# A change to a kernel

A Trainium2 kernel in raw Bass. Each change is traced through the code before it is run; then its result is given, and at the end why.

## The inputs

From the reference program:

~~~python
D_MODEL = 1024
BATCH = 1
SEQ = 512
DEPTH = 1
DEC_BATCH = 8
DEC_SEQ = 8
PAST_LEN = 4096
PAGE_SIZE = 128
MLA_HEADS = 16
QK_NOPE = 64
QK_ROPE = 32
QK_DIM = QK_NOPE + QK_ROPE
V_DIM = 64
Q_LORA = 384
KV_LORA = 256
ROPE_THETA = 10000.0
Q_BLOCK = 128
MLA_WIDTH = MLA_HEADS * V_DIM
SCALE = QK_DIM ** -0.5
RW_HEADS = 16
RW_HEAD = 64
RW_WIDTH = RW_HEADS * RW_HEAD
DECAY_LORA = 64
A_LORA = 64
N_SHIFT = 3 * RW_WIDTH + DECAY_LORA + A_LORA
RMS_EPS = 1e-6
GN_EPS = 64e-5
SPLITS = (Q_LORA, KV_LORA, QK_ROPE, MLA_WIDTH, N_SHIFT, RW_WIDTH, D_MODEL, D_MODEL)
N_IN = Q_LORA + KV_LORA + QK_ROPE + MLA_WIDTH + N_SHIFT + RW_WIDTH + 2 * D_MODEL
kernel_name = "mla_rwkv7_gated_hybrid_step"
~~~

The reference program's inputs, by name, type and shape:

~~~text
x_prompt: float32 [1, 512, 1024]
x_sample: float32 [8, 8, 1024]
c_prompt: float32 [1, 1024]
c_sample: float32 [8, 1024]
cache_kv: float32 [320, 128, 256]
cache_kpe: float32 [320, 128, 32]
cache_kinv: float32 [320, 128, 16]
state_wkv: float32 [8, 16, 64, 64]
state_shift: float32 [8, 3200]
page_table: int32 [8, 32]
w_ada: float32 [1024, 3072]
b_ada: float32 [3072]
g_norm: float32 [1024]
w_in: float32 [1024, 7968]
g_qa: float32 [384]
w_uq: float32 [384, 16, 96]
g_kva: float32 [256]
w_uk: float32 [256, 16, 64]
w_uv: float32 [256, 16, 64]
g_q: float32 [96]
g_k: float32 [96]
w_pa: float32 [1024, 1024]
mu_shift: float32 [3200]
w0: float32 [1024]
w_decay2: float32 [64, 1024]
a0: float32 [1024]
w_a2: float32 [64, 1024]
k_k: float32 [1024]
k_a: float32 [1024]
r_k: float32 [16, 64]
gn_g: float32 [1024]
gn_b: float32 [1024]
w_pb: float32 [1024, 1024]
w_out: float32 [1024, 1024]
~~~

## The kernel

This version passes the check below. Parts that the changes do not touch are left out, as marked.

~~~python
import itertools
import numpy as np
import concourse.bass as bass
from concourse import mybir
from contextlib import ExitStack
F32 = mybir.dt.float32
I32 = mybir.dt.int32
ALU = mybir.AluOpType
ACT = mybir.ActivationFunctionType
AX = mybir.AxisListType
P = 128
D = 1024
KT = D // P
SEQ = 512
PB = SEQ // P
NB = PB + 1
# ... lines 17 to 21 left out
NP = H // 2
NOPE, ROPE, QK = 64, 32, 96
VD = 64
QL, KL = 384, 256
# ... lines 26 to 46 left out
def front(nc, I, O, M):
    with ExitStack() as ctx:
        sb = lambda name, shape: ctx.enter_context(nc.sbuf_tensor("fr_" + name, shape, F32))
# ... lines 50 to 70 left out
        ssq, rt = sb("ssq", [P, NB, 4]), sb("rt", [P, NB, 2])
# ... lines 72 to 74 left out
        late = wl[:, :, :].rearrange("p k n -> p (k n)")
        kn, keys = late[:, 0:MW].rearrange("p (h d) -> p h d", d=NOPE), late[:, MW:MW + H * QK].rearrange("p (h d) -> p h d", d=QK)
        vs = late[:, MW + H * QK:3 * MW + H * QK].rearrange("p (a n) -> p a n", a=2)
# ... lines 78 to 100 left out
        M.set_, M.cnew_done, M.front_done, M.front_stored, M.kn_sb, M.qc_sb, M.gate_sb, M.gate_mm = set_, cnew_done, front_done, stored, kn_sb, qc_sb, gate_sb, gate_mm
# ... lines 102 to 166 left out
        M.last_store = last_store
# ... lines 168 to 332 left out
        def _(act):
# ... lines 334 to 366 left out
            def square_latents(ts, u):
# ... lines 368 to 378 left out
                nc.scalar.activation(rt[:, a:b, :], rt[:, a:b, :], ACT.Sqrt).then_inc(lat_rt, 1)
# ... lines 380 to 441 left out
        def _(dve):
# ... lines 443 to 446 left out
            def normalise_x(t):
                dve.wait_ge(x_rt, t + 1)
                v.reciprocal(rx[0:rows(t), t:t + 1], sx[0:rows(t), t, 1:2])
                dve.drain()
# ... lines 451 to 456 left out
            def conditioning():
# ... lines 458 to 461 left out
                dve.drain()
# ... lines 463 to 471 left out
            def modulate(c):
# ... lines 473 to 480 left out
                dve.drain()
# ... lines 482 to 486 left out
                dve.drain()
# ... lines 488 to 497 left out
            def latents(ts, u):
# ... lines 499 to 501 left out
                dve.drain()
                v.tensor_scalar(rt[:, a:b, :], ssq[:, a:b, 0:2], EPS, None, ALU.add).then_inc(lat_ms, 1)
                dve.wait_ge(lat_rt, u + 1)
                v.reciprocal(rt[:, a:b, :], rt[:, a:b, :])
                dve.drain()
                for t in ts:
                    r = RB[t // 2 % 2][:, (t % 2) * REST:(t % 2 + 1) * REST]
                    v.scalar_tensor_tensor(qan[:, t, :], L[t][:, 0:QL], rt[:, t, 0:1], gqa[:, :], ALU.mult, ALU.mult)
                    v.scalar_tensor_tensor(clat[:, t, 0:P], L[t][:, QL:512], rt[:, t, 1:2], gkva[:, 0:P], ALU.mult, ALU.mult)
                    v.scalar_tensor_tensor(clat[:, t, P:KL], r[:, 0:P], rt[:, t, 1:2], gkva[:, P:KL], ALU.mult, ALU.mult)
                    v.tensor_tensor(ka[:, t % 2, :], r[:, P:REST], ck[:, t, :], ALU.mult)
                    v.tensor_tensor(kb[:, t % 2, :], r[:, P:REST], sk[:, t, :], ALU.mult)
                    dve.drain()
                    turn(kpr[:, t, :], ka[:, t % 2, :], kb[:, t % 2, :]).then_inc(lat_n, 1)
            def turn_queries(t):
                v.tensor_tensor(ra[:, :, :], q[:, :, NOPE:QK], bc(cq[:, t, :], H, 1), ALU.mult)
                v.tensor_tensor(rb[:, :, :], q[:, :, NOPE:QK], bc(sq_[:, t, :], H, 1), ALU.mult)
                dve.drain()
                return turn(q[:, :, NOPE:QK], ra[:, :, :], rb[:, :, :])
            def norms(t):
# ... lines 522 to 524 left out
                dve.drain()
# ... lines 526 to 528 left out
                dve.drain()
                v.tensor_scalar(st[:, 1, :], st[:, 1, :], ssq[:, t, 3:4], None, ALU.add)
                dve.drain()
# ... lines 532 to 534 left out
                dve.drain()
# ... lines 536 to 542 left out
                else:
                    v.tensor_copy(M.kinvnew[:, :], st[0:SB, 1, :])
                    v.tensor_tensor(q[:, :, :], q[:, :, :], bc(st[:, 0, :], QK, 2), ALU.mult)
                    dve.drain()
                    turn_queries(t)
                    v.tensor_tensor(gq[:, 0:NOPE], gq[:, 0:NOPE], gk[:, 0:NOPE], ALU.mult)
                    dve.drain()
                    v.tensor_tensor(M.qg[0:SB, :, :], q[0:SB, :, 0:NOPE], bc(gq[0:SB, 0:NOPE], H, 1), ALU.mult)
                    v.tensor_copy(M.qpe[:, :, :], q[0:SB, :, NOPE:QK]).then_inc(k_done, 1)
            latents((0, 1), 0)
            latents((2, 3), 1)
            latents((4,), 2)
            for t in range(NB):
                norms(t)
            dve.wait_ge(gate_b_in, 16)
            dve.wait_ge(gate_sb, 2)
            v.tensor_tensor(M.gate[0:R, :], M.gate[0:R, :], gate_b[:, :], ALU.add).then_inc(front_done, 1)
def prompt(nc, I, M):
    with ExitStack() as ctx:
        sb = lambda name, shape: ctx.enter_context(nc.sbuf_tensor("pr_" + name, shape, F32))
        ps = lambda name: ctx.enter_context(nc.psum_tensor("pr_" + name, [P, 512], F32))
        sem = lambda name: nc.alloc_semaphore("p_" + name)
        qh = [sb(f"qh{i}", [QK, 2, SEQ]) for i in range(2)]
        kh = [sb(f"kh{i}", [QK, 2, SEQ]) for i in range(2)]
        vh = [sb(f"vh{i}", [P, PB, P]) for i in range(2)]
        tri, pair_rows = sb("tri", [P, P]), sb("pair_rows", [2 * PB, PB, P])
        mx, nmx, rs, ri, riT = sb("mx", [P, 8]), sb("nmx", [P, 8]), sb("rs", [P, 2, 8]), sb("ri", [P, 8]), sb("riT", [8, P])
        M.wuk, pb, pT = sb("wuk", [P, 2, MW]), sb("pb", [P, 2, SEQ]), sb("pT", [P, 4, SEQ])
        M.zraw = sb("zraw", [P, NP, USED])
        M.spare = pb[:, :, :].rearrange("p a t -> p (a t)")
        psS, psT, psO, psB = [ps(f"psS{i}") for i in range(3)], ps("psT"), ps("psO"), ps("psB")
        psZ = [ps("psZ0"), ps("psZ1")]
        NG = BD * PAGES // P
        listed = I["page_table"].rearrange("b n -> (b n)")
        page_of = ctx.enter_context(nc.sbuf_tensor("pr_page_of", [P, NG], I32))
        staged = M.pages[1][:, :, :, :].rearrange("p g c n -> p (g c n)")
        kpe_g, kinv_g = staged[:, 0:PS * ROPE], staged[:, PS * ROPE:PS * (ROPE + H)]
        pages_listed, gathered, gathered_out = sem("pages_listed"), sem("gathered"), sem("gathered_out")
        fixed_in, heads_in = sem("fixed_in"), [sem("heads_in0"), sem("heads_in1")]
        scores, maxed, exped, tr, tr_sb, pv, z_mm, z_tanh, z_sb, inv, inv_tr, inv_sb, spread, o_sb, gated = (
            sem(n) for n in ("scores", "maxed", "exped", "tr", "tr_sb", "pv", "z_mm", "z_tanh", "z_sb", "inv", "inv_tr", "inv_sb", "spread", "o_sb", "gated"))
        w_v = I["w_in"].rearrange("(k p) n -> p k n", p=P)
        NU = 2 * PB
        ALL = NP * NU
# ... lines 587 to 593 stand in the diff
            sp.wait_ge(M.kn_sb, 2 * NB)
            sp.dma_start(tri[:, :], I["tri"]).then_inc(fixed_in, 16)
            sp.dma_start(pair_rows[:, :, :], I["pair_rows"]).then_inc(fixed_in, 16)
            def load(hp):
                b = hp % 2
                for which, dst in ((0, qh[b]), (1, kh[b])):
                    sp.dma_start(dst[:, :, :], M.qk_dram[which, 2 * hp:2 * hp + 2, :, :].rearrange("h d t -> d h t")).then_inc(heads_in[b], 16)
                sp.dma_start(vh[b][:, :, :], M.v_dram[:, hp * P:(hp + 1) * P].rearrange("(b t) n -> t b n", t=P)).then_inc(heads_in[b], 16)
            load(0)
            load(1)
            M.last_store(sp)
            for hp in range(2, NP):
                sp.wait_ge(z_mm, 2 * (hp - 1))
                sp.dma_start(M.wz[hp % 2][:, :, :], w_v[:, :, C_ZA + hp * P:C_ZA + (hp + 1) * P]).then_inc(M.wz_in[hp % 2], 16)
                sp.wait_ge(pv, PB * (hp - 1))
                load(hp)
        @block.gpsimd
        def _(pool):
            pool.wait_ge(M.front_done, 1)
            pool.wait_ge(M.front_stored, 80)
            for a in range(NG):
                pool.dma_start(page_of[:, a:a + 1], listed[a * P:(a + 1) * P].rearrange("(p o) -> p o", o=1)).then_inc(pages_listed, 16)
            pool.dma_start(M.table[:, :], listed.rearrange("(a n) -> a n", a=1)).then_inc(pages_listed, 16)
            nc.gpsimd.memset(M.pages[0][:, :, :, KL:KL + 1], 1.0).then_inc(M.set_, 1)
            pool.wait_ge(pages_listed, 16 * (NG + 1))
            def heads_landed(hp):
                pool.wait_ge(heads_in[hp % 2], 48 * (hp // 2 + 1))
            for a in range(NG):
                if a > 0:
                    pool.wait_ge(gathered_out, 32 * a)
                    heads_landed(4)
                for dst, src in ((kpe_g, "cache_kpe"), (kinv_g, "cache_kinv")):
                    nc.gpsimd.indirect_dma_start(out=dst, out_offset=None, in_=I[src].rearrange("n p r -> n (p r)"),
                                                 in_offset=bass.IndirectOffsetOnAxis(ap=page_of[:, a:a + 1], axis=0)).then_inc(gathered, 16)
                if a == 0:
                    for g in range(G):
                        _load_group(pool, I, M, 0, g, M.pages_in[0][g])
                pool.wait_ge(gathered, 32 * (a + 1))
                heads_landed(3 + 2 * a)
                for src, dst in ((kpe_g, M.kpe_dram), (kinv_g, M.kinv_dram)):
                    rows = slice(a * P * QP, (a + 1) * P * QP)
                    pool.dma_start(dst[rows, :].rearrange("(n k) c -> n (k c)", k=QP), src).then_inc(gathered_out, 16)
            pool.dma_start(M.wuk[:, :, :], I["w_uk"].rearrange("(k p) h d -> p k (h d)", p=P)).then_inc(M.wuk_in, 16)
            pool.wait_ge(gathered_out, 32 * NG)
            nc.gpsimd.memset(M.pages[1][:, :, :, KL:KL + 1], 1.0).then_inc(M.set_, 1)
            _load_kpe(pool, M, 0, M.keys_in[0])
            for s in range(2):
                _load_kinv(pool, M, s, M.keys_in[s])
            for g in range(G):
                if g % 3 == 0:
                    heads_landed(min(6 + g // 3, NP - 1))
                _load_group(pool, I, M, 1, g, M.pages_in[1][g])
        @block.tensor
        def _(pe):
            def score(u):
                hp, qb, hh = u // NU, u % NU // 2, u % 2
                if u % NU == 0:
                    pe.wait_ge(heads_in[hp % 2], 48 * (hp // 2 + 1))
                if u >= 3:
                    pe.wait_ge(exped, u - 2)
                nc.tensor.matmul(psS[u % 3][:, 0:cols(u)], qh[hp % 2][:, hh, qb * P:(qb + 1) * P], kh[hp % 2][:, hh, 0:cols(u)],
                                 start=True, stop=True).then_inc(scores, 1)
            def gates(pieces):
                for m in pieces:
                    e, k = m // KT, m % KT
                    hp, h = e // 2, e % 2
                    if k == 0:
                        if h == 0:
                            pe.wait_ge(M.wz_in[hp % 2], 16 * (hp // 2 + 1))
                        if e >= 2:
                            pe.wait_ge(z_sb, e - 1)
# ... lines 665 to 670 stand in the diff
                    pe.wait_ge(tr_sb, u)
                for kb in range(cols(u) // P):
                    last = nc.tensor.transpose(psT[:, kb * P:(kb + 1) * P], pb[:, u % 2, kb * P:(kb + 1) * P], M.ident[:, :])
                last.then_inc(tr, 1)
            def values(n):
                hp, qb = n // PB, n % PB
                pe.wait_ge(tr_sb, 2 * n + 2)
                if qb == 0 and hp > 0:
                    pe.wait_ge(o_sb, hp)
                for kb in range(qb + 1):
                    for hh in range(2):
                        last = nc.tensor.matmul(psO[hh * VD:(hh + 1) * VD, qb * P:(qb + 1) * P], vh[hp % 2][:, kb, hh * VD:(hh + 1) * VD],
                                                pT[:, (2 * n + hh) % 4, kb * P:(kb + 1) * P], start=(kb == 0), stop=(kb == qb))
                last.then_inc(pv, 1)
            def inverse_rows(hp):
                pe.wait_ge(inv, hp + 1)
                if hp > 0:
                    pe.wait_ge(o_sb, hp)
                nc.tensor.transpose(psB[0:8, 0:P], ri[:, :], M.ident[:, :]).then_inc(inv_tr, 1)
            def inverse_spread(hp):
                pe.wait_ge(inv_sb, hp + 1)
                for qb in range(PB):
                    last = nc.tensor.matmul(psB[:, qb * P:(qb + 1) * P], pair_rows[:, qb, :], riT[:, :], start=True, stop=True)
                last.then_inc(spread, 1)
            pe.wait_ge(M.kn_sb, 2 * NB)
            pe.wait_ge(M.qc_sb, NB)
            gates(range(0, 10))
            pe.wait_ge(M.gate_sb, 2)
            pe.wait_ge(fixed_in, 32)
            score(0)
            score(1)
            gates(range(10, 2 * KT))
            for u in range(ALL + 1):
                hp, w = u // NU, u % NU
                if u + 2 < ALL:
                    score(u + 2)
# ... lines 707 to 713 stand in the diff
                    inverse_spread(hp - 1)
                if u < ALL:
                    transposes(u)
                if w == NU - 1:
                    inverse_rows(hp)
        @block.vector
        def _(dve):
            v = nc.vector
            dve.drain()
            dve.wait_ge(fixed_in, 32)
            def top(u):
                hp, qb, nk, c = u // NU, u % NU // 2, cols(u), u % 8
                h = 2 * hp + u % 2
                dve.wait_ge(scores, u + 1)
                v.tensor_tensor(psS[u % 3][:, qb * P:nk], psS[u % 3][:, qb * P:nk], tri[:, :], ALU.add)
                dve.drain()
                v.tensor_reduce(mx[:, c:c + 1], psS[u % 3][:, 0:nk], AX.X, ALU.max)
                dve.drain()
                v.scalar_tensor_tensor(nmx[:, c:c + 1], mx[:, c:c + 1], -1.0, M.qs[:, qb, h:h + 1], ALU.mult, ALU.mult).then_inc(maxed, 1)
            def inverses(hp):
                dve.wait_ge(exped, NU * (hp + 1))
                if hp > 0:
                    dve.wait_ge(inv_tr, hp)
                v.reciprocal(ri[:, :], rs[:, hp % 2, :]).then_inc(inv, 1)
            def inverses_to_sbuf(hp):
                dve.wait_ge(inv_tr, hp + 1)
                v.tensor_copy(riT[:, :], psB[0:8, 0:P]).then_inc(inv_sb, 1)
            def output(hp):
                dve.wait_ge(spread, hp + 1)
                dve.wait_ge(pv, PB * (hp + 1))
                v.tensor_copy(M.oaT[:, hp, 0:SEQ], psB[:, :])
# ... lines 745 to 750 stand in the diff
                dve.wait_ge(z_tanh, e + 1)
                if e % 2 == 0:
                    half = M.zraw[:, hp, 0:HT]
                    v.scalar_tensor_tensor(half, half, 1.0, psZ[0][:, 0:HT], ALU.add, ALU.mult).then_inc(z_sb, 1)
                else:
# ... lines 756 to 763 stand in the diff
                    top(u)
                hp, w = u // NU, u % NU
                if hp > 0:
                    if w == 0:
                        inverses(hp - 1)
                    if w == 1:
                        inverses_to_sbuf(hp - 1)
                    if w == 2:
                        if u >= ALL:
                            gates_of(u)
                        output(hp - 1)
                if u < ALL + 2:
                    gates_of(u)
        @block.scalar
        def _(act):
            def exponentials(u):
                hp, qb, c = u // NU, u % NU // 2, u % 8
                h = 2 * hp + u % 2
                act.wait_ge(maxed, u + 1)
                if u >= 2:
                    act.wait_ge(tr, u - 1)
                if c == 0 and hp >= 2:
                    act.wait_ge(inv, hp - 1)
                nc.scalar.activation(pb[:, u % 2, 0:cols(u)], psS[u % 3][:, 0:cols(u)], ACT.Exp, bias=nmx[:, c:c + 1], scale=M.qs[:, qb, h:h + 1],
                                     accum_out=rs[:, hp % 2, c:c + 1]).then_inc(exped, 1)
            def transposed_to_sbuf(u):
                act.wait_ge(tr, u + 1)
                if u >= 4:
                    act.wait_ge(pv, u // 2 - 1)
                nc.scalar.copy(pT[:, u % 4, 0:cols(u)], psT[:, 0:cols(u)]).then_inc(tr_sb, 1)
            def gates_tanh(e):
                act.wait_ge(z_mm, e + 1)
                nc.scalar.activation(M.zraw[:, e // 2, e % 2 * HT:(e % 2 + 1) * HT], psZ[e % 2][:, 0:HT], ACT.Tanh, scale=0.5).then_inc(z_tanh, 1)
            act.wait_ge(M.front_done, 1)
            act.wait_ge(M.cnew_done, 1)
            act.wait_ge(M.front_stored, 80)
            exponentials(0)
            exponentials(1)
            gates_tanh(0)
            gates_tanh(1)
            for u in range(ALL):
                transposed_to_sbuf(u)
                if u + 2 < ALL:
# ... lines 807 to 814 stand in the diff
        qpe4 = ctx.enter_context(nc.sbuf_tensor("ab_qpe4", [SB, H, P // ROPE, ROPE], F32))
        ukT = M.wuk[:, :, :]
# ... lines 817 to 823 stand in the diff
        def products(pe, rt):
            if rt == 0:
                pe.wait_ge(uk_sb, 1)
# ... lines 827 to 832 stand in the diff
            last.then_inc(mm, 1)
        def product_by_batch(e, copy, rt, odd):
            e.wait_ge(mm, 3 + rt)
            copy(M.qlT[:, rt, :, odd:H:2, :], product_banks[rt][odd][:, :].rearrange("p (h b t) -> p b h t", h=8, t=TD)).then_inc(ev, 1)
        M.absorb_products, M.product_by_batch, M.absorb_tr, M.uk_sb, M.absorb_ev = products, product_by_batch, tr, uk_sb, ev
        @block.tensor
        def _(pe):
            pe.wait_ge(M.exped, 2 * PB * NP)
            pe.wait_ge(M.tr_sb, 2 * PB * NP)
            pe.wait_ge(M.wuk_in, 16)
            for k in range(2):
# ... lines 844 to 856 stand in the diff
                last.then_inc(mm, 1)
        @block.scalar
        def _(act):
            nc.scalar.copy(qpe4[:, :, :, :], bc(M.qpe[:, :, :], P // ROPE, 2)).then_inc(act_sb, 1)
            quarters = M.to_quarters.rearrange("p (j b r) -> p j b r", j=P // ROPE, b=P // ROPE)
            nc.scalar.copy(quarters, bc(M.ident[:, :].rearrange("p (j r) -> p j r", r=ROPE), P // ROPE, 2))
            act.wait_ge(tr, 2)
            for n in range(2):
                nc.scalar.copy(ukT[:, 1, 512 * n:512 * n + 512], bank[2 + n][:, :])
            act.wait_ge(tr, 3)
            nc.scalar.copy(qgT[:, :, :], bank[6][:, :].rearrange("p (a t) -> p a t", t=SB)).then_inc(act_sb, 1)
            act.wait_ge(M.pv, PB * NP)
        @block.vector
        def _(dve):
            v = nc.vector
            v.memset(M.kpenewT[:, :], 0.0)
            dve.wait_ge(tr, 1)
            for n in range(2):
                last = v.tensor_copy(ukT[:, 0, 512 * n:512 * n + 512], bank[n][:, :])
            last.then_inc(uk_sb, 1)
            dve.drain()
            dve.wait_ge(tr, 3)
            v.tensor_copy(M.kpenewT[0:ROPE, 0:SB], bank[4][0:ROPE, 0:SB]).then_inc(tr_sb, 1)
            for half in range(2):
                dve.wait_ge(mm, half + 1)
                v.tensor_copy(M.qpT[:, :, 8 * half:8 * half + 8, :], half_bank[half][:, :].rearrange("p (h b t) -> p b h t", h=8, t=TD)).then_inc(ev, 1)
G, GP = 8, 4
ROW = H * TD
C1 = KL + 1
QP = P // GP
def _load_group(e, I, M, s, g, landed):
    for q in (0, 2, 1, 3) if g % 2 == 0 else (2, 0, 3, 1):
        at = s * PAGES + GP * g + q
        page = e.value_load(M.table[0:1, at:at + 1], min_val=0, max_val=M.n_phys - 1)
        src = I["cache_kv"][bass.ds(page, 1), :, :].rearrange("a (k c) n -> (a k) c n", c=GP)
        e.dma_start(M.pages[s % 2][q * QP:(q + 1) * QP, g, :, 0:KL], src).then_inc(landed, 16)
def _load_kpe(e, M, s, landed):
    rows = slice(s * G * P, (s + 1) * G * P)
# ... lines 895 to 898 left out
def sample(nc, I, M):
    with ExitStack() as ctx:
        sb = lambda name, shape: ctx.enter_context(nc.sbuf_tensor("sa_" + name, shape, F32))
        ps = lambda name: ctx.enter_context(nc.psum_tensor("sa_" + name, [P, 512], F32))
        sem = lambda name: nc.alloc_semaphore("s_" + name)
        PAIRS, LAG = G // 2, 5
        NCH = PAIRS + 1
        LOADS_SP, LOADS_POOL = (0, 2, 4, 6, 7), (1, 3, 5)
        NCB, ALL = KL // ROPE, PAIRS * BD
# ... lines 908 to 915 left out
        S = M.kpe[1][:, :, :].rearrange("p g c -> p (g c)")
# ... lines 917 to 930 left out
        M.last_sample = last
# ... lines 932 to 973 left out
            load_queries(1)
            sp.wait_ge(M.gated, NP)
            sp.dma_start(M.oa_dram[:, :, 0:SEQ], M.oaT[:, :, 0:SEQ]).then_inc(M.oa_stored, 16)
            for s in range(2, BD):
                sp.wait_ge(kT_sb, 2 * s)
                _load_kpe(sp, M, s, kpe_in)
                sp.wait_ge(weighted, G * (s - 1) + 2)
                _load_kinv(sp, M, s, kinv_in)
                load_queries(s)
                for g in LOADS_SP:
                    sp.wait_ge(pv, G * (s - 2) + g + 1)
                    _load_group(sp, I, M, s, g, pages_in[g])
            w_v = I["w_in"].rearrange("(k p) n -> p k n", p=P)
            free = lambda g: sp.wait_ge(pv, G * (BD - 2) + g + 1)
            free(0)
            for half, at in enumerate((S_WL, S_AL)):
                sp.dma_start(M.w_lora[:, :, 64 * half:64 * half + 64], w_v[:, :, C_SH + at:C_SH + at + 64]).then_inc(M.early_in, 16)
            free(2)
            _load_vectors(sp, I, M)
            sp.dma_start(M.head_mask, I["head_mask"]).then_inc(M.early_in, 16)
            sp.dma_start(M.seg, bc(I["segments"], P, 0)).then_inc(M.early_in, 16)
            free(5)
            for n in (1, 0, 2):
                at = C_SH + (S_R, S_K, S_V)[n]
                sp.dma_start(M.w_first[:, n, :, :], w_v[:, :, at:at + P]).then_inc(M.w_in[n], 16)
            free(6)
            sp.dma_start(M.w_first[:, 3, :, :], w_v[:, :, C_ZB:C_ZB + P]).then_inc(M.wz_next_in, 16)
            sp.wait_ge(exped, NCH * (BD - 1) + 1)
            w_uv = I["w_uv"].rearrange("(k p) h d -> p k (h d)", p=P)
            sp.dma_start(kT[:, :, :].rearrange("p g t -> p (g t)"), w_uv[:, 0, :]).then_inc(own_in, 16)
            sp.dma_start(wuv1[:, :], w_uv[:, 1, :]).then_inc(own_in, 16)
        @block.tensor
        def _(pe):
            def scores(i):
                n, k = i // PAIRS, i % PAIRS
                pe.wait_ge(cT_sb, i + 1)
                if k % 2 == 0:
# ... lines 1011 to 1016 stand in the diff
                    pe.wait_ge(copied, 2 * i)
                for b in range(GP):
                    rows = rows_of(b)
                    nc.tensor.matmul(psS[:, b, 0:2 * P], M.qpT[rows, n, :, :].rearrange("p h t -> p (h t)"), kT[rows, 2 * k:2 * k + 2, :].rearrange("p g t -> p (g t)"),
                                     start=True, stop=False)
                for a in range(NCB):
                    for b in range(GP):
                        rows = rows_of(b)
                        done = nc.tensor.matmul(psS[:, b, 0:2 * P], q4[n % 2][rows, a, :], cT(i)[rows, a, :], start=False, stop=(a == NCB - 1))
                done.then_inc(scored, 1)
            def scores_to_keys(i):
                for h in range(2):
                    pe.wait_ge(copied, 2 * i + h + 1)
                    if i > 0:
                        pe.wait_ge(weighted, weighted_by(i - 1, h))
                    for c in range(GP):
                        at = (h * GP + c) * P
                        done = nc.tensor.transpose(psT[h][:, c * P:(c + 1) * P], S[:, at:at + P], M.ident[:, :])
                    done.then_inc(turned, 1)
            def first_queries():
                pe.wait_ge(M.absorb_ev, 6)
                pe.wait_ge(M.o_sb, NP)
                for r in range(2):
                    for j in range(GP):
                        done = nc.tensor.matmul(psT[r][:, j * P:(j + 1) * P], M.to_quarters[:, j * P:(j + 1) * P], M.qlT[:, r, 0, :, :].rearrange("p h t -> p (h t)"), start=True, stop=True)
                    done.then_inc(turned, 1)
            def own_tokens(half):
                ns = slice(4 * half, 4 * half + 4)
                got = own_bank[half][0:SB, :]
                for r in range(2):
                    nc.tensor.matmul(got, M.cnewT[:, r, 0:SB], M.qlT[:, r, ns, :, :].rearrange("p n h t -> p (n h t)"), start=(r == 0), stop=False)
                nc.tensor.matmul(got, M.kpenewT[:, 0:SB], M.qpT[:, ns, :, :].rearrange("p n h t -> p (n h t)"), start=False, stop=True).then_inc(turned, 1)
            def top_to_rows(s):
                pe.wait_ge(topped, s + 1)
                if s >= 2:
                    pe.wait_ge(o_T, s - 1)
                nc.tensor.transpose(psM[:, 256:384], top1[:, :], M.ident[:, :]).then_inc(top_tr, 1)
            def top_to_columns(s):
                pe.wait_ge(top_row, s + 1)
                nc.tensor.transpose(psM[:, 384:512], topb[:, :], M.ident[:, :]).then_inc(top_bc, 1)
            def weights_times_latents(s, g):
                if g == 0 and s > 0:
                    pe.wait_ge(o_raw, s)
                if g == 0 and s < 2:
                    pe.wait_ge(M.set_, s + 2)
                pe.wait_ge(exped, NCH * s + g // 2 + 2)
                for c in range(GP):
                    done = nc.tensor.matmul(psO[:, 0:C1], STs[s % 2][:, GP * g + c, :], M.pages[s % 2][:, g, c, :], start=(g == 0 and c == 0), stop=False)
                if g == G - 1:
                    done = nc.tensor.matmul(psO[:, 0:C1], own_w[:, s % 2, :], M.cnew[:, :], start=False, stop=True)
                done.then_inc(pv, 1)
            def latents_to_columns(s):
                pe.wait_ge(o_sb, s + 1)
                pe.wait_ge(top_taken, min(s + 2, BD))
                if s > 0:
                    pe.wait_ge(o_T, s)
# ... lines 1073 to 1080 stand in the diff
                n, k = i // PAIRS, i % PAIRS
                scores(i)
                if i < 2:
                    own_tokens(i)
                if i >= LAG:
                    weights_times_latents((i - LAG) // PAIRS, (i - LAG) % PAIRS * 2)
                if n >= 1 and k == 0:
                    top_to_rows(n - 1)
                if i >= LAG:
                    weights_times_latents((i - LAG) // PAIRS, (i - LAG) % PAIRS * 2 + 1)
                if n >= 2 and k == 2:
                    latents_to_columns(n - 2)
                scores_to_keys(i)
                if n >= 1 and k == 0:
                    top_to_columns(n - 1)
            def values_up():
                pe.wait_ge(o_T, BD)
                pe.wait_ge(own_in, 48)
                for h in range(H):
                    o = psT[0][VD * (h % 2):VD * (h % 2) + VD, (h // 2) * SB:(h // 2 + 1) * SB]
                    for r, wuv in enumerate((kT[:, :, :].rearrange("p g t -> p (g t)"), wuv1)):
                        done = nc.tensor.matmul(o, wuv[:, h * VD:(h + 1) * VD], olT[:, r, h, :], start=(r == 0), stop=(r == 1))
                done.then_inc(up, 1)
            last.weights_times_latents, last.top_to_rows, last.top_to_columns = weights_times_latents, top_to_rows, top_to_columns
            last.latents_to_columns, last.values_up = latents_to_columns, values_up
        @block.scalar
        def _(act):
            def scores_to_sbuf(i):
                act.wait_ge(scored, i + 1)
                got = psS[:, :, 0:2 * P].rearrange("q p (c j) -> q p c j", j=QP)
                for h in range(2):
                    if i > 0:
                        act.wait_ge(turned, turned_by(i - 1, h))
                    cs = slice(GP * h, GP * h + GP)
                    nc.scalar.copy(S.rearrange("q (c p j) -> q p c j", c=2 * GP, p=GP)[:, :, cs, :], got[:, :, cs, :]).then_inc(copied, 1)
            def exponentials(s, c):
                if c == 0:
                    act.wait_ge(centred, NCH * s + 1)
                    if s >= 2:
                        act.wait_ge(pv, G * (s - 1))
                    nc.scalar.activation(own_w[:, s % 2, :], ownS[:, s, :], ACT.Exp, scale=SCALE).then_inc(exped, 1)
                act.wait_ge(centred, NCH * s + c + 2)
                part = part_of(s, c)
                nc.scalar.activation(part, part, ACT.Exp, scale=SCALE).then_inc(exped, 1)
            def output_raw(s):
                act.wait_ge(pv, G * (s + 1))
                if s > 0:
                    act.wait_ge(o_sb, s)
                nc.scalar.copy(olr[:, :], psO[:, 0:C1]).then_inc(o_raw, 1)
            def output_to_sbuf(s):
                act.wait_ge(o_tr, s + 1)
# ... lines 1132 to 1139 stand in the diff
            for i in range(ALL):
                n, k = i // PAIRS, i % PAIRS
                if n >= 2 and k == 1:
                    output_raw(n - 2)
                if n >= 1 and k > 0:
                    exponentials(n - 1, (0, 0, 2, 3)[k])
                scores_to_sbuf(i)
                if n >= 1 and k == 1:
                    exponentials(n - 1, 1)
                if n >= 2 and k == 3:
                    output_to_sbuf(n - 2)
            last.exponentials, last.output_raw, last.output_to_sbuf = exponentials, output_raw, output_to_sbuf
        @block.vector
        def _(dve):
            v = nc.vector
            def latents_by_blocks(i):
                n, k = i // PAIRS, i % PAIRS
                for g in (2 * k, 2 * k + 1):
                    wait_pages(dve, n, g)
                if i == LAG:
                    dve.wait_ge(M.oa_stored, 16)
                if i >= 2:
                    dve.wait_ge(scored, i - 1)
                got = M.pages[n % 2][:, 2 * k:2 * k + 2, :, 0:KL].rearrange("p g c n -> p (g c) n").rearrange("p c (a i) -> p c a i", i=ROPE)
                v.transpose(cT(i).rearrange("p a (c j) -> p c a j", j=QP), got).then_inc(cT_sb, 1)
            def keys_by_blocks(n, half):
                if n == 0:
                    dve.wait_ge(M.keys_in[0], 32)
                else:
                    dve.wait_ge(kpe_in, 16 * n)
                    dve.wait_ge(scored, PAIRS * (n - 1) + 2 * half + 2)
                gs = slice(4 * half, 4 * half + 4)
                v.transpose(kT[:, gs, :].rearrange("p g t -> p (g t)"), M.kpe[0][:, gs, :].rearrange("p g t -> p (g t)")).then_inc(kT_sb, 1)
            def own_weighted(half):
                ns = slice(4 * half, 4 * half + 4)
                mine = ownS[:, ns, :].rearrange("k n (h t) -> k n h t", t=TD)
                dve.wait_ge(turned, 3 if half == 0 else turned_by(1, 0) - 1)
                v.tensor_tensor(mine, own_bank[half][0:SB, :].rearrange("k (n h t) -> k n h t", h=H, t=TD), bc(bc(M.kinvnew[:, :], TD, 2), 4, 1),
                                ALU.mult).then_inc(weighted, 1)
                dve.drain()
# ... lines 1180 to 1182 left out
            def weighted_scores(n, g):
# ... lines 1184 to 1191 left out
                    dve.wait_ge(pv, G * (n - 2) + g + 1)
                group = ST[:, GP * g:GP * g + GP, :].rearrange("p a (h t) -> p a h t", t=TD)
                ki = M.kinv[n % 2][:, g, :].rearrange("p (a h) -> p a h", h=H)
                v.tensor_tensor(group, psT[g % 2][:, :].rearrange("p (a h t) -> p a h t", h=H, t=TD), bc(ki, TD, 3), ALU.mult).then_inc(weighted, 1)
                flat = lambda k: ST[:, GP * k:GP * k + GP, :].rearrange("p a r -> p (a r)")
                if g > 0:
                    dve.drain()
                    v.tensor_tensor(top4[:, :], flat(0) if g == 1 else top4[:, :], flat(g), ALU.max)
                if g == G - 1:
                    dve.drain()
                    v.tensor_tensor(top4[0:SB, 0:ROW], top4[0:SB, 0:ROW], ownS[:, n, :], ALU.max)
                    dve.drain()
                    v.tensor_reduce(top1[:, :], top4[:, :].rearrange("p (a r) -> p r a", a=GP), AX.X, ALU.max).then_inc(topped, 1)
            def spread_top(s):
                dve.wait_ge(top_tr, s + 1)
                v.tensor_reduce(topr[:, :], psM[:, 256:384], AX.X, ALU.max)
                dve.drain()
                v.tensor_copy(topb[:, :], topr[:, 0:1].to_broadcast([ROW, P])).then_inc(top_row, 1)
                dve.wait_ge(top_bc, s + 1)
                v.tensor_copy(topB[:, :], psM[:, 384:512]).then_inc(top_taken, 1)
                dve.drain()
                v.tensor_tensor(ownS[:, s, :], ownS[:, s, :], topB[0:SB, :], ALU.subtract).then_inc(centred, 1)
            def centre(s, c):
                part = part_of(s, c)
                v.tensor_tensor(part, part, bc(topB[:, :], 2 * GP, 1), ALU.subtract).then_inc(centred, 1)
            def output(s):
                if s + 1 < BD:
                    dve.wait_ge(o_raw, s + 1)
                    got = olr
                else:
                    dve.wait_ge(pv, G * BD)
                    got = psO
                if s > 0:
                    dve.wait_ge(o_tr, s)
                v.reciprocal(ri[:, :], got[:, KL:C1])
                dve.drain()
                v.tensor_scalar(ol[:, :], got[:, 0:KL], ri[:, 0:1], None, ALU.mult).then_inc(o_sb, 1)
# ... lines 1229 to 1235 stand in the diff
            for i in range(ALL):
                n, k = i // PAIRS, i % PAIRS
                for g in range(2 if i > 0 else 0):
                    weighted_scores((i - 1) // PAIRS, (i - 1) % PAIRS * 2 + g)
                if 0 < i < ALL - 1:
                    latents_by_blocks(i + 1)
                if i == 1:
                    own_weighted(1)
                if n >= 1 and k == 0:
                    spread_top(n - 1)
                    centre(n - 1, 0)
                    keys_by_blocks(n, 1)
                if n >= 1 and k == 1:
                    centre(n - 1, 1)
                    centre(n - 1, 2)
                    if n >= 2:
                        output(n - 2)
                if n >= 1 and k == 2:
                    centre(n - 1, 3)
                if k == 3 and n + 1 < BD:
                    keys_by_blocks(n + 1, 0)
            for g in range(2):
                weighted_scores(BD - 1, G - 2 + g)
            def gate_samples():
                dve.wait_ge(up, 1)
                o = psT[0][:, :].rearrange("p (a t) -> p a t", t=SB)
                v.scalar_tensor_tensor(M.zas[:, :, :], M.zas[:, :, :], 0.5, o, ALU.mult, ALU.mult).then_inc(gated, 1)
            last.spread_top, last.centre, last.output, last.gate_samples = spread_top, centre, output, gate_samples
            last.chunks = PAIRS
V_MU, V_MULA, V_W0, V_A0, V_KK, V_KA, V_RK, V_GG, V_GB = 0, 24, 25, 33, 41, 49, 57, 65, 73
NVEC = 81
LEVELS, QB = (1, 2, 4, 8, 16), 32
USED = SEQ + SB
HT = USED // 2
EARLY_IN = 16 * (2 + 17 + 2)
def _load_vectors(sp, I, M):
    rows = lambda name, a, n: I[name][a:a + n * P].rearrange("(k p) -> k p", p=P)
# ... lines 1273 to 1284 left out
def rwkv(nc, I, O, M):
    with ExitStack() as ctx:
        sb = lambda name, shape: ctx.enter_context(nc.sbuf_tensor("rw_" + name, shape, F32))
# ... lines 1288 to 1294 left out
        M.see, M.lev = (ctx.enter_context(nc.sbuf_tensor(n, shape, I32)) for n, shape in (("see", [P, 2, 512]), ("lev", [P, len(LEVELS), QB])))
        s0p, ZRm = sb("s0p", [P, BD, P]), sb("ZRm", [P, BD * (P + TD)])
        XT0, W5, Phi = sb("XT0", [RH, 2 * PB, RH]), sb("W5", [P, 2 * PB, RH]), sb("Phi", [P, PB, RH])
        s_in, bkT, S = sb("s_in", [RH, BD, P]), sb("bkT", [P, 2, P]), sb("S", [P, PB + 1, P])
        bonus, M.ob = sb("bonus", [P, 2, USED]), sb("ob", [P, USED])
        o, om = sb("o", [P, NU, RH]), sb("om", [P, 2, NU])
        s_out, M.uvm = sb("s_out", [RH, BD, P]), sb("uvm", [P, BD, P])
# ... lines 1302 to 1310 left out
        bank = [ctx.enter_context(nc.psum_tensor(f"rw_bank{i}", [P, 512], F32)) for i in range(8)]
# ... lines 1312 to 1328 left out
        M.oa_in, M.sp_sb, M.sn_out, M.o_sb, M.o_read, M.z_sb, M.ob_sb = oa_in, sp_sb, sn_out, o_sb, o_read, z_sb, ob_sb
# ... lines 1330 to 1351 left out
        M.sn_stored = sn_stored
# ... lines 1353 to 1951 left out
        def _(act):
            a = nc.scalar
            vcol = lambda at: M.vec[:, at:at + 1]
            def gates(p):
                for h, cols in enumerate((F0, F1)):
                    for n, at in enumerate((V_W0, V_A0)):
                        act.wait_ge(lora_mm, 4 * p + 2 * h + n + 1)
                        if p and n == h == 0:
                            act.wait_ge(prepared, p)
                        b = bank[n if p else FIRST_LORA[2 * h + n]]
                        a.activation(sa[:, n, cols], b[:, 0:HT], ACT.Sigmoid, bias=vcol(at + p)).then_inc(sa_sb, 1)
# ... lines 1963 to 2112 left out
            gates(0)
# ... lines 2114 to 2124 left out
            for i in range(NP):
# ... lines 2126 to 2129 left out
                if more:
                    gates(p)
# ... lines 2132 to 2190 left out
        def _(dve):
            v = nc.vector
            tt, ts, stt = v.tensor_tensor, v.tensor_scalar, v.scalar_tensor_tensor
            dr = dve.drain
# ... lines 2195 to 2462 left out
def merge_buffers(nc, M):
    with ExitStack() as ctx:
# ... lines 2465 to 2468 left out
        M.obT, M.shrow, M.oa_back = at(0, KT, USED), at(4608, 3, P)[0:(KT + 1) * (1 + BD)], at(4992, KT, USED)
        M.w_last = at(15360, 2, KT, P)
        M.sums = [[at(n, KT // 2, P) for n in places] for places in ((9600, 10112, 10624), (12800, 13440, 17472), (11520, 12032, 14080))]
        M.gss, M.sel = at(14592, D // 2), at(15104, 2 * P)
        M.late_gates = at(17984, 10, USED)
        M.of_oa = at(23744, 4, KT // 2, HT)
        M.xb, M.xs, M.acc = [at(23744, D), at(24768, D)], at(25792, D // 2), at(26304, 2, 512)
        M.merge_bank = [ctx.enter_context(nc.psum_tensor(f"me_bank{i}", [P, 512], F32)) for i in range(8)]
def merge(nc, I, O, M):
    sem = lambda name: nc.alloc_semaphore("m_" + name)
    shrow, obT, oaT, xb, xs, acc = M.shrow, M.obT, M.oa_back, M.xb, M.xs, M.acc
    sel, gs, gss, bank, kept = M.sel, M.gs, M.gss, M.merge_bank, M.kept
    x_in, y_out = [sem("x_in0"), sem("x_in1"), sem("x_in2")], [sem(f"y_out{i}") for i in range(3)]
    M.branch_in, M.fixed_in, wo_in, sh_stored = sem("branch_in"), sem("fixed_in"), [sem("wo_in0"), sem("wo_in1")], sem("sh_stored")
# ... lines 2483 to 2496 left out
    gate_of = lambda m, j: M.sgf[:, 2 * j + m, :] if j < 3 else M.late_gates[:, 2 * (j - 3) + m, :]
# ... lines 2498 to 2504 left out
    through = {p: i + 1 for i, p in enumerate(PRODUCTS)}
# ... lines 2506 to 2564 left out
    def moving_sums(pool, kind):
# ... lines 2566 to 2569 left out
        pool.drain()
        q.tensor_tensor(t2, src[:, K2, F1], t1, ALU.subtract)
        pool.drain()
        q.tensor_tensor(t4, src[:, K2, F0], t2, ALU.subtract).then_inc(moved, 1)
    def stationary_sums(pool, u):
# ... lines 2575 to 2578 left out
        pool.drain()
        q.tensor_tensor(s2, s1, a1[:, K1, :], ALU.subtract)
        q.tensor_tensor(a2[:, K1, :], a1[:, K1, :], a2[:, K1, :], ALU.subtract)
        pool.drain()
# ... lines 2583 to 2725 left out
    def vector(dve):
# ... lines 2727 to 2732 left out
        def add(u, n):
# ... lines 2734 to 2746 left out
            dve.drain()
            v.tensor_tensor(mine[:, cols], mine[:, cols], term, ALU.mult).then_inc(added, 1)
            if kind == 2:
                dve.drain()
                merged(j + (n > 20), cols, n == 21)
        def direct(u):
# ... lines 2753 to 2756 left out
            if kind == 2:
                dve.drain()
# ... lines 2759 to 2772 left out
        for b in range(PB):
            for n in range(2):
# ... lines 2775 to 2782 left out
                dve.drain()
# ... lines 2784 to 2787 left out
        dve.drain()
        v.tensor_tensor(xs[:, :], xs[:, :], acc[:, 0, :], ALU.add).then_inc(y_sb, 1)
    M.merge = Shared()
    M.merge.sync, M.merge.shifts, M.merge.tensor, M.merge.scalar, M.merge.vector = sync, shifts, tensor, scalar, vector
    M.merge.gpsimd, M.merge.moving_sums, M.merge.stationary_sums, M.merge.early_loads = gpsimd, moving_sums, stationary_sums, early_loads
# ... lines 2793 to 2829 left out
    M = Shared()
    M.n_phys = I["cache_kv"].shape[0]
    M.v_dram = nc.dram_tensor("v_scratch", [SEQ, MW], F32, kind="Internal").ap()
    M.qk_dram = nc.dram_tensor("qk_scratch", [2, H, QK, SEQ], F32, kind="Internal").ap()
    M.oa_dram, M.ob_dram = (nc.dram_tensor(n + "_scratch", [P, KT, TOK], F32, kind="Internal").ap() for n in ("oa", "ob"))
    M.q_dram = nc.dram_tensor("q_lat_scratch", [ROPE, KL // ROPE, BD, ROW], F32, kind="Internal").ap()
    M.kpe_dram = nc.dram_tensor("kpe_scratch", [BD * G * P, GP * ROPE], F32, kind="Internal").ap()
    M.kinv_dram = nc.dram_tensor("kinv_scratch", [BD * G * P, GP * H], F32, kind="Internal").ap()
    M.w_in, M.wz_next_in = [nc.alloc_semaphore(f"w_in{n}") for n in range(3)], nc.alloc_semaphore("wz_next_in")
    M.early_in = nc.alloc_semaphore("early_in")
    M.pages_in = [[nc.alloc_semaphore(f"pages_in{b}{g}") for g in range(G)] for b in range(2)]
    M.keys_in = [nc.alloc_semaphore(f"keys_in{b}") for b in range(2)]
    M.cleared, M.oa_stored = nc.alloc_semaphore("cleared"), nc.alloc_semaphore("oa_stored")
# ... lines 2843 to 2846 left out
        M.ident = hold(whole, "ident_sb", [P, P])
        M.ones = hold(whole, "ones_sb", [P, P])
        M.hT = hold(whole, "hT", [P, KT, TOK])
        M.gate = hold(whole, "gate", [P, D])
        M.big = hold(whole, "big", [P, G * GP * C1])
# ... lines 2852 to 2856 left out
        M.w_lora, M.la = view(0, KT, P), view(0, TOK)
        M.vec_rows, M.ss_rows = view(slots, P)[0:NVEC, :], view(slots + P, 9, P)
        M.zs, M.zb = view(slots, USED), view(slots + USED, USED)
        M.head_mask, M.seg = view(slots + 10 * P, P), view(slots + 11 * P, TOK)
        M.w_first = view(slots + 16 * P, 4, KT, P)
        M.osq, M.ident2, M.ident4 = view(7 * slots, 2 * NB, RH), view(7 * slots + 2 * NB * RH, RH), view(7 * slots + (2 * NB + 1) * RH, QB)
# ... lines 2863 to 2910 left out
    I = {name[3:]: nc.dram_tensor(name, a.shape, mybir.dt.from_np(a.dtype), kind="ExternalInput").ap() for name, a in arrays.items()}
# ... lines 2912 to 2915 left out
~~~

## The check

Each version is built for the chip and then run in the instruction-level simulator with its race detector on. The run must end, and the outputs must be finite and agree with the reference within bounds. A version can fail by a data race, a semaphore race, a deadlock, NaN or inf, wrong values, a read of memory that it has not written, or a refusal by the build. The simulator fills memory that was never written with NaN and refuses most reads of bytes that still belong to an earlier tile. The race detector takes semaphore waits and drains, with what follows from them, as order. Queue order serves between TensorE's matmuls and transposes, except in the row-tile case below; on another engine it does not order a compute instruction's write after an earlier compute instruction's read, whatever the distance. It also counts as data races, when nothing orders them, two engines on one PSUM bank and 32-partition quadrant, reads included; two matmuls from different row tiles of one tiling mode into one bank and quadrant; and two Pool instructions in which different Q7 cores both read or both write the same 16 partitions, the cores being counted from each operand's start partition. A wait on an engine's compute instruction covers its earlier compute instructions. Most reads of SBUF or PSUM bytes last written under another tensor's name are refused, padding included.

## Change 1, to the kernel above

~~~diff
--- before.py
+++ after.py
@@ -587,7 +587,8 @@
         block = M.block
         M.exped, M.tr_sb, M.zraw_sb, M.pv, M.o_sb, M.gated = exped, tr_sb, z_sb, pv, o_sb, gated
         cols = lambda u: (u % NU // 2 + 1) * P
-        in_pair = lambda hp: (0, 3, 3, 2, 2, 2, 2, 2) if hp == 0 else (2, 2, 2, 2, 1, 2, 1, 2) if hp + 1 < NP else (1, 1, 1, 1, 1, 2, 2, 1)
+        in_pair = lambda hp: (0, 3, 3, 2, 2, 2, 2, 2) if hp == 0 else (2, 2, 2, 1, 1, 2, 1, 2) if hp + 1 < NP else (1, 1, 1, 1, 1, 2, 1, 1)
+        LATE = 2 * NP - 1
         begun = list(itertools.accumulate((n for hp in range(NP) for n in in_pair(hp)), initial=2 * KT))
         @block.sync
         def _(sp):
@@ -665,6 +666,7 @@
                     last = nc.tensor.matmul(psZ[h][:, 0:HT], M.wz[hp % 2][:, k, :], M.hT[:, k, h * HT:(h + 1) * HT], start=(k == 0), stop=(k == KT - 1))
                     if k == KT - 1:
                         last.then_inc(z_mm, 1)
+            M.late_gates_of = gates
             def transposes(u):
                 pe.wait_ge(exped, u + 1)
                 if u > 0:
@@ -707,7 +709,7 @@
                 if u < ALL:
                     gates(range(begun[u], begun[u + 1]))
                 else:
-                    gates(range(begun[u], 2 * KT * NP))
+                    gates(range(begun[u], LATE * KT))
                 if u >= 2 and u % 2 == 0:
                     values(u // 2 - 1)
                 if w == 0 and hp > 0:
@@ -745,6 +747,9 @@
                 dve.drain()
                 v.tensor_tensor(M.oaT[:, hp, 0:SEQ], psO[:, :], M.oaT[:, hp, 0:SEQ], ALU.mult).then_inc(o_sb, 1)
                 dve.drain()
+                if hp + 1 < NP:
+                    gated_output(hp)
+            def gated_output(hp):
                 v.scalar_tensor_tensor(M.oaT[:, hp, 0:SEQ], M.zraw[:, hp, 0:SEQ], 0.5, M.oaT[:, hp, 0:SEQ], ALU.mult, ALU.mult).then_inc(gated, 1)
             def twice_silu(e):
                 hp = e // 2
@@ -756,8 +761,15 @@
                     half = M.zraw[:, hp, HT:SEQ]
                     v.scalar_tensor_tensor(half, half, 1.0, psZ[1][:, 0:SEQ - HT], ALU.add, ALU.mult)
                     v.scalar_tensor_tensor(M.zas[:, hp, :], M.zraw[:, hp, SEQ:USED], 1.0, psZ[1][:, SEQ - HT:HT], ALU.add, ALU.mult).then_inc(z_sb, 1)
+            def late_gates(step):
+                if step == 0:
+                    twice_silu(LATE)
+                    v.drain()
+                else:
+                    gated_output(NP - 1)
+            M.late_gates_by_dve = late_gates
             def gates_of(u):
-                for e in (0, 1) if u == 1 else range(begun[u - 3] // KT, begun[u - 2] // KT if u - 2 < ALL else 2 * NP) if u >= 3 else ():
+                for e in (0, 1) if u == 1 else range(begun[u - 3] // KT, begun[u - 2] // KT if u - 2 < ALL else LATE) if u >= 3 else ():
                     twice_silu(e)
             for u in range(ALL + 3):
                 if u < ALL:
@@ -807,8 +819,9 @@
                     exponentials(u + 2)
                 for e in range(begun[u] // KT, begun[u + 1] // KT):
                     gates_tanh(e)
-            for e in range(begun[ALL] // KT, 2 * NP):
+            for e in range(begun[ALL] // KT, LATE):
                 gates_tanh(e)
+            M.late_gates_by_act = lambda: gates_tanh(LATE)
 def absorb(nc, I, M):
     with ExitStack() as ctx:
         sem = lambda name: nc.alloc_semaphore("b_" + name)
@@ -817,7 +830,7 @@
         qgT = M.spare[:, 0:NP * SB].rearrange("p (h t) -> p h t", t=SB)
         bank = [ctx.enter_context(nc.psum_tensor(f"ab_bank{i}", [P, 512], F32)) for i in range(8)]
         M.to_quarters = M.kpe[1][:, :, :].rearrange("p g c -> p (g c)")[:, 0:4 * P]
-        half_bank, product_banks = (bank[7], bank[5]), ((bank[2], bank[3]), (bank[4], bank[6]))
+        half_bank, product_banks = (bank[0], bank[5]), ((bank[2], bank[3]), (bank[4], bank[6]))
         tr, tr_sb, mm, ev, act_sb = (sem(n) for n in ("tr", "tr_sb", "mm", "ev", "act_sb"))
         uk_sb = sem("uk_sb")
         block = M.block
@@ -827,6 +840,8 @@
                 pe.wait_ge(tr_sb, 1)
                 pe.wait_ge(act_sb, 2)
             for h in range(H):
+                if h == 8 and rt == 0:
+                    M.late_gates_of(range((2 * NP - 1) * KT + 3, (2 * NP - 1) * KT + 5))
                 b = 64 * (h % 2)
                 last = nc.tensor.matmul(product_banks[rt][h % 2][:, (h // 2) * SB:(h // 2 + 1) * SB], ukT[b:b + 64, rt, (h // 2) * P:(h // 2 + 1) * P],
                                         qgT[b:b + 64, h // 2, :], start=True, stop=True)
@@ -844,13 +859,14 @@
                 for hp in range(NP):
                     last = nc.tensor.transpose(bank[2 * k + hp // 4][:, (hp % 4) * P:(hp % 4 + 1) * P], M.wuk[:, k, hp * P:(hp + 1) * P], M.ident[:, :])
                 last.then_inc(tr, 1)
-            pe.wait_ge(M.zraw_sb, 2 * NP)
+            pe.wait_ge(M.zraw_sb, 2 * NP - 1)
             for hp in range(NP):
                 nc.tensor.transpose(bank[6][:, hp * SB:(hp + 1) * SB],
                                     M.qg[0:SB, :, :].rearrange("t h d -> t (h d)")[:, hp * P:(hp + 1) * P], M.ident[0:SB, 0:SB])
             pe.wait_ge(M.o_sb, NP)
             nc.tensor.transpose(bank[4][0:ROPE, 0:SB], M.kpenew[:, :], M.ident[0:SB, 0:SB]).then_inc(tr, 1)
             pe.wait_ge(act_sb, 1)
+            pe.wait_ge(uk_sb, 1)
             for half in range(2):
                 for h in range(8):
                     last = nc.tensor.transpose(half_bank[half][:, h * SB:(h + 1) * SB], qpe4[:, 8 * half + h, :, :].rearrange("p a d -> p (a d)"), M.ident[0:SB, 0:SB])
@@ -1011,6 +1027,7 @@
                     pe.wait_ge(kT_sb, 2 * n + k // 2 + 1)
                 if n == 0 and k == 0:
                     pe.wait_ge(first_q_sb, 2)
+                    pe.wait_ge(M.zraw_sb, 2 * NP)
                 elif k == 0:
                     pe.wait_ge(q_in[n % 2], 16 * GP * ((n + 1) // 2))
                 if i > 0:
@@ -1073,8 +1090,11 @@
                 for r in range(2):
                     done = nc.tensor.transpose(psM[:, r * P:(r + 1) * P], ol[:, r * P:(r + 1) * P], M.ident[:, :])
                 done.then_inc(o_tr, 1)
+            late = (2 * NP - 1) * KT
+            M.late_gates_of(range(late, late + 3))
             pe.wait_ge(M.uk_sb, 1)
             M.absorb_products(pe, 0)
+            M.late_gates_of(range(late + 5, late + KT))
             M.absorb_products(pe, 1)
             first_queries()
             for i in range(ALL):
@@ -1132,8 +1152,9 @@
                 for r in range(2):
                     done = nc.scalar.copy(olT[:, r, :, s * TD:(s + 1) * TD], psM[:, r * P:(r + 1) * P].rearrange("p (h t) -> p h t", t=TD))
                 done.then_inc(o_T, 1)
-            for rt in range(2):
-                M.product_by_batch(act, nc.scalar.copy, rt, 1)
+            M.product_by_batch(act, nc.scalar.copy, 0, 1)
+            M.late_gates_by_act()
+            M.product_by_batch(act, nc.scalar.copy, 1, 1)
             for r in range(2):
                 act.wait_ge(turned, r + 1)
                 nc.scalar.copy(q4[0][:, GP * r:GP * r + GP, :], psT[r][:, :].rearrange("p (a x) -> p a x", x=ROW)).then_inc(first_q_sb, 1)
@@ -1229,7 +1250,9 @@
             keys_by_blocks(0, 0)
             M.product_by_batch(dve, v.tensor_copy, 0, 0)
             latents_by_blocks(0)
+            M.late_gates_by_dve(0)
             M.product_by_batch(dve, v.tensor_copy, 1, 0)
+            M.late_gates_by_dve(1)
             keys_by_blocks(0, 1)
             latents_by_blocks(1)
             own_weighted(0)
~~~

### Trace

1. The hunks, in order.
 - `in_pair`: middle pairs go from 14 to 13 pieces, the last pair from 10 to 9. `LATE = 15`.
 - `M.late_gates_of = gates`: PE, `psZ`, `M.wz`, `M.hT`, `z_mm`.
 - The tail `gates` stops at `LATE * KT`.
 - `output` calls `gated_output` only for `hp + 1 < NP`: `oaT`, `zraw`, `gated`.
 - `late_gates` on DVE: `twice_silu(15)`, `v.drain()`, `gated_output(7)`. `gates_of` ends at `LATE`.
 - The ACT tail ends at `LATE`; `M.late_gates_by_act` is added.
 - `half_bank[0]` goes from bank 7 to bank 0.
 - `products` gains two pieces at `h == 8`, rt 0.
 - PE in `absorb`: the `zraw_sb` wait drops to 15, and a wait on `uk_sb` is added.
 - `scores(0)` gains a wait for `zraw_sb` 16.
 - The sample PE prologue gains pieces around the products; ACT gets the tanh between its product copies; DVE gets the two late steps.

2. Piece counts. NP = 8, KT = 8, NU = 8, ALL = 64. `begun[0]` = 16; pair 0 adds 16, giving `begun[8]` = 32. Six pairs of 13 give `begun[56]` = 110. The last pair gives 111, 112, 113, 114, 115, 117, 118, 119. At u = 64 PE runs `range(119, 120)`, the last piece of e = 14. The late pieces are 120–122, 123–124 (`+3` to `+5`) and 125–127: eight pieces, k = 0 to 7, each once. The k = 7 piece raises `z_mm` to 16.

3. Does every e get its tanh and its silu exactly once? ACT's loop covers e = 2 to 13 through `begun[u + 1] // KT`; its tail is `range(119 // 8, 15)`, so e = 14. DVE at u = 65 has `range(117 // 8, 118 // 8)`, which is empty. At u = 66, w = 2 and `u >= ALL`, so `gates_of(66)` runs `range(118 // 8, 15)`, which is e = 14, before `output(7)`. e = 15 comes from the late calls only. `z_tanh` and `z_sb` reach 15, then 16. The counts agree.

4. Can the slower gate schedule block the prompt loop? Gate e waits `z_sb` for e − 1, so for silu(e − 2), which DVE does at u' + 3 if PE finished that gate in iteration u'. In between lie the eight pieces of e − 1, at two per iteration or fewer after pair 0, so PE starts e at u' + 4 or later. By then `score(u' + 3)` has been issued, and the `inverse_spread` that DVE may want at w = 2 was issued in iteration u' + 1. Pair 0 is unchanged. No cycle.

5. The sync queue waits `z_mm >= 2 * (hp - 1)` ahead of `load(hp)`, and `score(8 hp)` is issued in iteration 8hp − 2. For hp = 7 the wait is for 96 pieces; `begun[48]` = 97, so they are done by iteration 47, before 54. For hp = 2 it is 16 pieces, done before the loop. Closed.

6. Dropping the `zraw_sb` wait in `absorb` to 15: what did it protect? Bank 6 takes the qg transposes. The prompt's eight PSUM tensors, in declaration order, put `psZ0` at bank 6 and `psZ1` at bank 7, provided nothing held precedes them. The last reader of `psZ0` is silu(14), which makes `z_sb` 15. That suffices for bank 6. A wait for 16 would have hung, since piece 120 is issued later on the same queue.

7. Bank 7 between the phases. Printed uses of `bank[...]` are 0 to 3, 6, 4, 5 and `half_bank`; with `half_bank = (bank[0], bank[5])` nothing writes bank 7 under an `ab_` name. Piece 120 has `start=True` and waits `z_sb >= 14`, which covers silu(13), the last reader of `psZ[1]`, and tanh(13) through `z_tanh`. ACT then reads after `z_mm` 16 and DVE after `z_tanh` 16. The reads see bytes written under the `psZ1` name.

8. Bank 0. PE writes the k = 0 transposes of `wuk` there and DVE copies them out, with `uk_sb` on the n = 1 copy, which covers n = 0. The new `pe.wait_ge(uk_sb, 1)` stands before the half transposes. DVE reaches `uk_sb` after `tr` 1, which PE raised earlier, so there is no cycle. `half_bank[0]` is filled over 8 × 64 = 512 columns and read after `mm` 1. PE next reuses PSUM outside the product banks and bank 7 in `first_queries`, behind `absorb_ev` 6.

9. Is the accumulation of e = 15 harmed by the interleaving? The products with `start=True` go to banks 2 and 3, then 4 and 6. The Trainium skill's PSUM page says `first_mm` clears bits only in the bank of its output. The bits of bank 7 survive from 120 to 127. The products' row tiles 0 and 64 write separate banks, and the late pieces use all rows in another bank.

10. Order in the sample prologue.
 - PE: 120–122, wait `uk_sb`, product 0 with 123–124 inside (`mm` 3), 125–127 (`z_mm` 16), product 1 (`mm` 4), `first_queries`.
 - ACT: product (0, 1) at `mm` 3, tanh(15) at `z_mm` 16, product (1, 1) at `mm` 4.
 - DVE: product (0, 0), latents 0, silu(15) at `z_tanh` 16, product (1, 0), `gated_output(7)`.
 Each wait refers to something issued without needing the waiter. `ev` reaches 6 only after DVE's product (1, 0), which follows silu(15), so `first_queries` is ordered after the last `psZ1` read, whichever bank `psT` holds. `scores(0)` waits for 16 as well.

11. DVE hazards. `twice_silu(15)` writes `zraw[:, 7, 288:512]` and `zas`; `v.drain()` follows; `gated_output(7)` reads `zraw[:, 7, 0:512]`. Its first half is from silu(14), long drained, and `oaT[:, 7]` was drained in `output(7)`. `gated` reaches 8, so `sp.wait_ge(M.gated, NP)` is met. The store of `oaT` then precedes latents 5, which waits `oa_stored`, well after the late steps. No cycle.

12. Do the operands still hold their data? `M.hT` is held under `whole`. `M.wz[1]` holds pair 7, whose load was awaited by e = 14: `hp % 2` = 1, count 64. No printed later load targets `M.wz`, but its placement is in left-out lines. `M.zraw` belongs to the prompt's stack, and the sample's tensors are allocated afterwards in left-out lines (908 to 930).

13. Which sample writes could reach `zraw[:, 7]` in the added lifetime? Before silu(15) DVE writes `kT` and `cT(0)`. `M.wuk` and `M.spare`, from the same stack, are read by the same prologue, so that layout already keeps some prompt buffers through the products. Whether it keeps `zraw[:, 7]` clear is not printed. No printed line shows an overlap.

14. Operands and names. The gate matmul keeps its 288 columns in one bank; ACT and DVE are legal on PSUM; each `scalar_tensor_tensor` has at most one PSUM input. The captured `pe`, `dve` and `act` belong to the shared `M.block`, and `M.absorb_products` is likewise called across phases. All names are set in earlier phases.

15. Weighing. Counts, banks and waits all close. The riskiest new access is silu(15)'s read of `psZ1` in bank 7 during the sample phase, closed by the `ev` 6 wait in `first_queries` and by the `zraw_sb` wait. What remains open is the unprinted placement of `zraw` and `wz`, which would show as a race or a refused read. The forecast is a pass.

Verdict before the run: it passes the check (chance of passing: 69 in 100).

### Result

The version failed with a data race.

~~~text
RaceCondition: Single-core race (core 0)
READ(pr_zraw) without proper synchronization with prior op WRITE(pr_zraw) which is Activation instruction #266, but this READ is only synchronized with Activation instructions through #264.
Prior Instruction I-3975 : ACT Activation wait:S[p_z_mm]>=12 out=[dt.float32@pr_zraw_set+3168:[[4608, 128], [1, 288]]] in=[dt.float32@pr_psZ1_set:[[512, 128], [1, 288]], 0, 0.5, 0] func=ActivationFunctionType.Tanh  update:S[p_z_tanh]++1
Current Instruction I-3542 : DVE TensorScalarPtr out=[dt.float32@oaT_set+3200:[[5120, 128], [1, 512]]] in=[dt.float32@pr_zraw_set+2880:[[4608, 128], [1, 512]], 0.5, dt.float32@oaT_set+3200:[[5120, 128], [1, 512]]] op0=AluOpType.mult reverse0=False op1=AluOpType.mult reverse1=False apply_transpose=False is_tensor_scalar_addr=False is_scalar_tensor_tensor=True is_tensor_tensor_scan=False negate_second_output=False  update:S[p_gated]++1
~~~

## Trying a fix

With `USED` = 576, offset 2880 is the start of pair 5, and 3168 its second half. DVE's `gated_output(5)` thus reads `zraw` before any wait covers tanh(11), the write behind `z_mm` 12.

`output(5)` runs at u = 50, ahead of `gates_of(50)`, so silu(11) needs `begun[47]` >= 96. The shortened middle `in_pair` gives 95; 14 pieces gave 100. Pair 6 has the same slip: `output(6)` at u = 58 needs `begun[55]` >= 112 and has 108, so silu(13) comes at u = 60.

A repair must put each gating after both silus and a wait or an explicit drain. Gating pair hp - 1 inside `output(hp)` does so for both pairs and keeps the change's schedule; swapping `gates_of` and `output` would mend only pair 5.

~~~diff
--- before.py
+++ after.py
@@ -748,6 +748,6 @@
                 v.tensor_tensor(M.oaT[:, hp, 0:SEQ], psO[:, :], M.oaT[:, hp, 0:SEQ], ALU.mult).then_inc(o_sb, 1)
                 dve.drain()
-                if hp + 1 < NP:
-                    gated_output(hp)
+                if hp > 0:
+                    gated_output(hp - 1)
             def gated_output(hp):
                 v.scalar_tensor_tensor(M.oaT[:, hp, 0:SEQ], M.zraw[:, hp, 0:SEQ], 0.5, M.oaT[:, hp, 0:SEQ], ALU.mult, ALU.mult).then_inc(gated, 1)
~~~

Gating of pairs 5 and 6 moves to u = 58 and 66; silu(11) and silu(13) run at 50 and 60, and `output`'s last drain stands between. `zraw` and `oaT` have a slice per pair, so nothing is overwritten meanwhile. `gated` counts seven in the loop and the eighth in the late step. The remaining risk is a hidden fault: the unprinted placement of `zraw` and `wz` during the sample prologue. A pass is somewhat likelier than not. Chance of passing: 66 in 100.

The patched version passed the check.

The run confirms that with pairs 0 to 6 each gated one `output` later the program ends with right values; the patched version was not run on a chip. It cures the order for pairs 5 and 6 together and adds no wait. It gives up prompt gating: pairs 0 to 4, already in order, are also multiplied a pair later. The late gates of the change stay whole.

## Why change 1 failed

The deciding rule is in the code: for the pairs between the first and the last, nothing but the counts in `in_pair` placed a pair's silus before the gating in its `output`; the wait that covers the tanh stands in `twice_silu`. In the passing kernel the longer middle tuple kept that order. After the patch the counts still decide it, but the gating comes eight iterations later, which the shorter tuple meets.

A chip would be harmed (not run): in DVE's program order the gate is multiplied in before the silu is formed, so even a landed tanh gives wrong values.

The trace in hindsight. No step compared the iteration of `output(hp)` with that of its silus for the pairs before the last. Step 3 asked "Does every e get its tanh and its silu exactly once?" and closed with "The counts agree." It checked order only for e = 14 against `output(7)`, where `if u >= ALL: gates_of(u)` stands first. Step 4 tested the slower schedule for deadlock only, and step 5 only the `z_mm` waits of the loads, although it had already computed `begun[48]` = 97.

Taking one middle trip, u = 50, would have shown it: the loop prints `output(hp - 1)` under `w == 2` and `gates_of(u)` below it, and `range(begun[47] // KT, begun[48] // KT)` is `range(11, 12)`.

Step 15 then weighed only the late gates and the unprinted placement, and "Counts, banks and waits all close" was false. The patched version's pass shows that the placement it left open did not fail the check.

To carry over. When a change thins a piecewise schedule whose consumer runs at a fixed iteration, recompute the cumulative count for every pair and compare it with that consumer's iteration, including the order of calls within it. Counting that each item runs once, and that nothing deadlocks, does not show it runs before its reader.
